# A change to a kernel

A Trainium2 kernel in raw Bass. Each change is traced through the code before it is run; then its result is given, and at the end why.

## The inputs

From the reference program:

~~~python
D_MODEL = 1024
BATCH = 1
SEQ = 512
DEPTH = 2
DEC_BATCH = 1
DEC_SEQ = 256
PAST_LEN = 128
GRID_W = 64
HEAD_DIM = 64
ROPE_THETA = 10000.0
NORM_EPS = 1e-6
Q_BLOCK = 128
A_Q_HEADS = 4
A_KV_HEADS = 2
CONV_CH = 256
CONV_WIDTH = 31
C_Q_HEADS = 4
C_KV_HEADS = 2
WINDOW = 128
GLA_HEADS = 4
GLA_DK = 64
GLA_DV = 64
GLA_RANK = 16
GLA_TAU = 16.0
GLA_CHUNK = 64
N_BRANCH = 4
BRANCH_W = 256
N_EXPERTS = 16
EXPERT_FF = 1024
EC_CAPACITY = 2
PLE_DIM = 256
A_COLS = (A_Q_HEADS + 2 * A_KV_HEADS) * HEAD_DIM
B_COLS = 2 * CONV_CH
C_COLS = (C_Q_HEADS + 2 * C_KV_HEADS) * HEAD_DIM
D_COLS = GLA_HEADS * (2 * GLA_DK + 2 * GLA_DV) + 2 * GLA_RANK
G_COLS = N_BRANCH * D_MODEL
IN_COLS = A_COLS + B_COLS + C_COLS + D_COLS + G_COLS
kernel_name = 'hybrid_parallel_encoder_ec_moe'
F32 = jnp.float32
~~~

The reference program's inputs, by name, type and shape:

~~~text
x_prompt: float32 [1, 512, 1024]
x_sample: float32 [1, 256, 1024]
p_prompt: float32 [2, 1, 512, 256]
p_sample: float32 [2, 1, 256, 256]
norm_mix: float32 [2, 1024]
w_in: float32 [2, 1024, 6688]
qk_norm: float32 [2, 2, 64]
sink_logit: float32 [2, 4]
conv_dw: float32 [2, 31, 256]
conv_dw_b: float32 [2, 256]
conv_ln_g: float32 [2, 256]
conv_ln_b: float32 [2, 256]
gla_w2: float32 [2, 2, 16, 256]
gla_b2: float32 [2, 2, 256]
gla_norm: float32 [2, 64]
w_branch: float32 [2, 4, 256, 1024]
w_out: float32 [2, 1024, 1024]
norm_ffn: float32 [2, 1024]
w_router: float32 [2, 1024, 16]
w_gate_e: float32 [2, 16, 1024, 1024]
w_up_e: float32 [2, 16, 1024, 1024]
w_down_e: float32 [2, 16, 1024, 1024]
norm_ple: float32 [2, 1024]
w_ple_gate: float32 [2, 1024, 1024]
w_ple_proj: float32 [2, 256, 1024]
norm_final: float32 [1024]
~~~

## The kernel

This version passes the check below. Parts that the changes do not touch are left out, as marked.

~~~python
from contextlib import ExitStack
import concourse.bass as bass
from concourse import mybir
import numpy as np
F32 = mybir.dt.float32
F32R = mybir.dt.float32r
I32 = mybir.dt.int32
U32 = mybir.dt.uint32
ALU = mybir.AluOpType
ACT = mybir.ActivationFunctionType
AX = mybir.AxisListType
DEPTH, D, SEQ, DEC = 2, 1024, 512, 256
TOK = SEQ + DEC
NT = TOK // 128
GROUPS = [(0, SEQ // 128), (SEQ // 128, NT)]
TILE_GROUP = [GROUPS[0]] * (SEQ // 128) + [GROUPS[1]] * (DEC // 128)
KT = D // 128
HD = 64
EPS = 1e-6
UC = 2592
# ... lines 21 to 24 left out
NE, CAPP, CAPS = 16, 2 * SEQ // 16, 2 * DEC // 16
CAP = CAPP + CAPS
# ... lines 27 to 37 left out
S_P = S_E + ES * NE
# ... lines 39 to 41 left out
LAND = [(R_E[j] + ES * NE // RING + (j < 8)) * 16 for j in range(RING)]
RAW, SPLIT = 8, 4
NF, FRAW, FSPLIT = NB * D // 128, 3, 2
F_ROPE, F_Z, F_ATT, F_CONV, F_GLA, F_SCAN, F_GLB, F_TAIL = 0, 5, 7, 16, 18, 24, 25, 31
NTAP = 8
F_UNITS = [n for n in range(44) if n >= 16 or n % 2 == 0]
T_N0, T_G, T_P, T_N1 = 0, 12, 24, 30
# ... lines 49 to 55 stand in the diff
AD_P, ADPL = 12, 24
K_ID = 0
K_WM = 128
K_CUM = K_WM + 384
K_IND = K_CUM + 6 * 128
K_GM = K_IND + 2
# ... lines 62 to 69 stand in the diff
    c[:, K_WM + 256:K_WM + 384] = np.where(i[None, :] <= i[:, None], 0, -1e30)
    same = (i[:, None] // 64) == (i[None, :] // 64)
    j, q = i[:, None], i[None, :]
# ... lines 73 to 77 left out
    for n, m in enumerate(mats):
        c[:, K_CUM + n * 128:K_CUM + (n + 1) * 128] = np.asarray(m, np.float32) / 16
# ... lines 80 to 96 left out
    sp = np.concatenate([-ts, ts], 1)
# ... lines 98 to 100 left out
def build(nc, x_p, x_s, p_p, p_s, norm_mix, w_in, qk_norm, sink, conv_w, conv_b, ln_g, ln_b, gla_w2, gla_b2,
# ... lines 102 to 104 left out
    with ctx:
        def sb(name, shape, dt=F32):
            return ctx.enter_context(nc.sbuf_tensor(name, shape, dt))
        def sem(name):
            return ctx.enter_context(nc.semaphore(name))
        x_d = nc.dram_tensor("x_res", [TOK, D], F32).ap()
# ... lines 111 to 141 left out
        M0 = U0 + (NT * UC * 4 + 31) // 32 * 32
# ... lines 143 to 146 left out
        def at(name, shape, off, dt=F32):
            return nc.alloc_sbuf_tensor_at(name, shape, dt, offset=off)
# ... lines 149 to 153 left out
        rows = at("rows", [128, NT, D], U0)
        gain = at("gain", [128, D], U0 + NT * D * 4)
        pp = at("pp", [128, NT, D], U0 + (NT * D + D) * 4)
        xnb = at("xnb", [128, 2, D], U0 + (2 * NT * D + D) * 4)
# ... lines 158 to 167 left out
        gates0 = at("gates0", [128, NB, NT, 128], M0 + 4 * 8192)
        gates = (gates0, u[:, :, 2048:2560].rearrange("p t (i n) -> p i t n", n=128))
        fhi = [at(f"fhi{n}", [128, KT, 128], R0 + (4 + 2 * n) * 4096, F32R) for n in range(FSPLIT)]
        flo = [at(f"flo{n}", [128, KT, 128], R0 + (5 + 2 * n) * 4096, F32R) for n in range(FSPLIT)]
        fout = [raw[3][:, 0:TOK], at("fout1", [128, TOK], M0 + MIX)[:]]
        e_at = [H0 + 4 * 4096, H0 + 2 * KT * TOK * 4]
        def moe(name, shape, dt=F32):
            n = 4
            for v in shape[1:]:
                n *= v
            off = e_at[0]
            e_at[0] = (off + n + 31) // 32 * 32
            assert e_at[0] <= e_at[1]
# ... lines 181 to 189 stand in the diff
        lsm = moe("lsm", [128, NT])
        scores = moe("scores", [64 + NE, DEC])
        upper = moe("upper", [NE, 2, CAPP])
# ... lines 193 to 200 stand in the diff
        top = moe("top", [64 + NE, CAPP])
        topi = moe("topi", [64 + NE, CAPP], U32)
        m_at = [M0]
        def mix(name, shape, dt=F32):
# ... lines 205 to 209 left out
            assert m_at[0] <= M0 + MIX, name
            return at(name, shape, off, dt)
        q01 = mix("q01", [128, 2, TOK], F32R)
        khA = mix("khA", [128, TOK], F32R)
# ... lines 214 to 261 left out
        PS = ctx.enter_context(nc.psum_tensor("PS", [128, 8, 512], F32))
# ... lines 263 to 267 left out
        s_used = sem("s_used")
        s_xin = [sem(f"s_xin{i}") for i in range(NT)]
# ... lines 270 to 280 left out
        s_tlo = sem("s_tlo")
        s_acc = sem("s_acc")
        s_ea = sem("s_ea")
# ... lines 284 to 335 left out
        s_ga = sem("s_ga")
        s_sil = sem("s_sil")
        s_hid = sem("s_hid")
# ... lines 339 to 346 stand in the diff
        wg_f = w_gate.rearrange("l e k n -> (l e k) n")
        wu_f = w_up.rearrange("l e k n -> (l e k) n")
        wd_f = w_down.rearrange("l e k n -> (l e k) n")
# ... lines 350 to 357 left out
        def branch_units(n):
            return [k for k, (kind, m) in enumerate(T_UNITS)
                    if (kind == "AB" and m == n) or (kind == "C" and 2 * m + 1 == n)]
        def branch_bank(k):
            kind, m = T_UNITS[k]
            return PS[:, (4, 3, 5)[m] if kind == "D" else 3, :].rearrange("p (k n) -> p k n", n=256)
# ... lines 364 to 368 left out
        def branch_dst(k, part):
            kind, m = T_UNITS[k]
            if kind == "AB":
# ... lines 372 to 383 stand in the diff
            return {F_Z + 1: 2, F_CONV + 1: 4}.get(f, 6)
        def gate_evicted(l, f):
# ... lines 386 to 388 left out
        def wait_alone(eng, sem_, value):
            value = eng.to_reg(value)
            eng.wait_ge(s_cst, 16)
            eng.wait_ge(sem_, value)
        def accumulated(eng, chunks, step_, t):
            if t < NT - 1:
                eng.wait_ge(s_acc, chunks * (NT - 1) + (t + 1))
            else:
                eng.wait_ge(s_used, step_ + (1 + SPLIT))
        @block.sync
        def _(sp):
# ... lines 400 to 406 left out
            def load_x(t, l=0):
# ... lines 408 to 410 left out
                sp.dma_start(rows[:, t, :], src).then_inc(s_xin[t], 16)
            load_x(0)
            sp.dma_start(cst[:, 0:128], consts[:, 0:128]).then_inc(s_id, 16)
            load_x(1)
            for l in range(DEPTH):
                for ck in range(NCH):
# ... lines 417 to 420 left out
                    if l == 0 and ck == 0:
                        sp.dma_start(cst[:, 128:K_N], consts[:, 128:K_N]).then_inc(s_cst, 16)
# ... lines 423 to 482 left out
                def expert(e, s):
                    if s < 16:
                        fetch(s % RING, (wg_f, wu_f)[s // 4 % 2], l * (NE * D) + e * D + s % 4 * 256, 2, s // 8 * 512, 512)
                    else:
                        j = s - 16
                        fetch(s % RING, wd_f, l * (NE * FF) + e * FF + (j // 4 * 512 + j % 2 * 256), 2, j // 2 % 2 * 512, 512)
# ... lines 489 to 498 left out
                store_row(NT - 1)
                for s in range(1, 4):
# ... lines 501 to 506 stand in the diff
                    sp.wait_ge(s_lo, l * SPL + (S_E + s - RING + 1 + RAW))
                    expert(0, s)
                with sp.Fori(0, NE - 1) as e:
# ... lines 510 to 521 stand in the diff
                sp.dma_start(dst, rows[:, t, :]).then_inc(s_yo, 16)
            sp.wait_ge(s_yo, 16 * NT)
        @block.gpsimd
        def _(pool):
            def wait(s, value):
                if isinstance(value, int):
                    pool.wait_ge(s, value)
                else:
                    wait_alone(pool, s, value)
            def load_gain(row):
                pool.dma_start(gain[:], row.broadcast_to([128, D])).then_inc(s_gain, 16)
            def store_x(ed):
                for t in range(NT):
                    wait(s_ed, ed + (t + 1))
                    pool.dma_start(x_d[t * 128:(t + 1) * 128, :], rows[:, t, :]).then_inc(s_xst[t], 16)
            def stored(n):
                for t in range(NT):
                    wait(s_xst[t], n * 16)
# ... lines 540 to 545 left out
            for l in range(DEPTH):
# ... lines 547 to 550 left out
                pool.dma_start(sink_b[:], sink[bass.ds(l, 1), :].broadcast_to([128, 4])).then_inc(s_small, 16)
# ... lines 552 to 555 left out
                pool.dma_start(lng[:], ln_g[bass.ds(l, 1), :].broadcast_to([128, 256])).then_inc(s_small, 16)
                pool.dma_start(lnb[:], ln_b[bass.ds(l, 1), :].broadcast_to([128, 256])).then_inc(s_small, 16)
                pool.dma_start(gng[:], gla_norm[bass.ds(l, 1), :].broadcast_to([128, HD])).then_inc(s_small, 16)
# ... lines 559 to 562 left out
                pool.dma_start(w2b[32:33, :], gla_b2.rearrange("l n c -> l (n c)")[bass.ds(l, 1), :]).then_inc(s_small, 16)
# ... lines 564 to 566 left out
                wait(s_small, l * NSM + NSM)
                wait(s_cst, 16)
                nc.gpsimd.tensor_scalar(gqk[:, 4:6, :], gqk[:, 4:6, :], 8.0, None, ALU.mult)
                nc.gpsimd.tensor_scalar(gng[:], gng[:], 8.0, None, ALU.mult).then_inc(s_smallx, 1)
                wait(s_ea, l * AAPL + 36 + 6)
                for t in range(NT):
# ... lines 573 to 584 left out
                    if t >= 2:
                        wait(s_tC, l * NT + t - 1)
                    nc.gpsimd.tensor_tensor(rC[:, t % 2], twice(c1), twice(c2), ALU.add)
                    pool.drain().then_inc(s_rC, 1)
                wait(s_tA, l * NT + NT)
                wait(s_tC, l * NT + NT)
                nc.gpsimd.memset(zT[:], 0.0).then_inc(s_zpad, 1)
                wait(s_ob, l * NT + NT)
# ... lines 593 to 596 left out
                for g in range(8):
                    G = gates[g % 2]
                    wait(s_gm[0], l * 8 + g + 1)
                    wait(s_gm[1], l * 8 + g + 1)
                    nc.gpsimd.tensor_tensor(G[:, 0], G[:, 0], G[:, 1], ALU.add).then_inc(s_ga1, 1)
                    pool.drain()
                    wait(s_gm[2], l * 8 + g + 1)
                    nc.gpsimd.tensor_tensor(G[:, 0], G[:, 0], G[:, 2], ALU.add).then_inc(s_ga2, 1)
                    pool.drain()
                    wait(s_gm[3], l * 8 + g + 1)
                    nc.gpsimd.tensor_tensor(merged[:, g, :].rearrange("p (t n) -> p t n", n=128), G[:, 0], G[:, 3],
                                            ALU.add).then_inc(s_mg, 1)
                wait(s_mg, l * 8 + 8)
                wait(s_used, l * SPL + (S_O + SPLIT))
                load_gain(norm_ffn[bass.ds(l, 1), :])
                store_x(l * ADPL + 6 + 6)
                wait(s_xn, l * 18 + 12)
                load_gain(norm_ple[bass.ds(l, 1), :])
                nc.gpsimd.memset(scores[:], -1.0).then_inc(s_scz, 1)
                stored(l * 2 + 1)
                for t in range(NT):
                    wait(s_h2[t], l * 16 + 16)
                wait(s_idx, l + 1)
                nc.gpsimd.tensor_copy(idx_g[:], idxT[:, 0:1])
# ... lines 621 to 630 stand in the diff
                                            in_offset=bass.IndirectOffsetOnAxis(ap=idx_g[:, 0:1], axis=0)
                                            ).then_inc(s_ga, 16)
# ... lines 633 to 639 stand in the diff
                    store_x(l * ADPL + AD_P + 6 + 6)
                else:
                    load_gain(norm_final.rearrange("(a d) -> a d", a=1))
        @block.scalar
        def _(act):
            A = nc.scalar.activation
            act.drain().then_inc(s_thi, 2)
            act.drain().then_inc(s_ea, 6)
            act.drain().then_inc(s_fev, 1)
            act.wait_ge(s_eps, 1)
            def hi_part(step, slot, w, landed):
                act.wait_ge(s_raw[slot], landed)
                act.wait_ge(s_used, step + 1)
                A(whi[slot % SPLIT][:, 0:w], raw[slot][:, 0:w], ACT.Copy).then_inc(s_hi, 1)
            def hi(step, j, w, rounds):
                hi_part(step, j % RAW, w, l * LAND[j % RAW] + ((rounds + j // RAW) * 16 + 16))
            def gate_hi(l, f):
                act.wait_ge(s_fraw[f % FRAW], l * (16 * len(range(f % FRAW, NF, FRAW))) + (f // FRAW * 16 + 16))
                act.wait_ge(s_fused, l * NF + f + 1)
                A(fhi[f % FSPLIT][:], raw[f % FRAW][:].rearrange("p (k n) -> p k n", n=128), ACT.Copy).then_inc(s_fhi, 1)
            def gate_out(l, f):
# ... lines 661 to 664 left out
                A(fout[f % 2], PS[:, b:b + 2, :].rearrange("p a n -> p (a n)")[:, 0:TOK], ACT.Copy).then_inc(s_fev, 1)
# ... lines 666 to 672 left out
            def t_hi(j, dst, src):
                act.wait_ge(s_tp, j + 1)
                A(dst, src, ACT.Copy).then_inc(s_thi, 1)
# ... lines 676 to 688 left out
            def u_out(l, ck, t):
# ... lines 690 to 700 left out
                A(u[:, t, ck * CW:(ck + 1) * CW], PS[:, t, 0:CW], ACT.Copy).then_inc(s_ea, 1)
            for t in range(2):
                act.wait_ge(s_xin[t], 16)
# ... lines 704 to 708 left out
            act.wait_ge(s_xin[2], 16)
# ... lines 710 to 713 left out
            act.wait_ge(s_xin[3], 16)
            norm_square(0, T_N0, 3)
            root(3)
            for l in range(DEPTH):
                norm_hi(l, T_N0, 2)
                if l == 0:
                    act.wait_ge(s_xin[4], 16)
# ... lines 721 to 723 left out
                if l == 0:
                    act.wait_ge(s_xin[5], 16)
# ... lines 726 to 815 left out
                for n in range(NT + 1):
                    buf = (E3 if n % 2 == 0 else TT)
                    old = (TT if n % 2 == 0 else E3)
                    if n < NT:
                        act.wait_ge(s_g[0], l * NT + n + 1)
                        A(zlT[0:32, :], PS[0:32, 0, 0:128], ACT.Copy).then_inc(s_g[1], 1)
# ... lines 822 to 865 left out
                for g in range(9):
# ... lines 867 to 871 left out
                    if g >= 1:
                        act.wait_ge(s_mg, l * 8 + g)
                        A(hT[0][:, g - 1, :], merged[:, g - 1, :], ACT.Copy).then_inc(s_mh, 1)
# ... lines 875 to 909 left out
                def p_out(n):
                    p_done(act, l, n)
                    act.wait_ge(s_h2[n % 6], l * 16 + 16)
                    A(pp[:, n % 6, n // 6 * 512:n // 6 * 512 + 512], PS[:, pp_bank(n), :], ACT.Copy).then_inc(s_pp1, 1)
# ... lines 914 to 918 left out
                    p_out(n)
                e_hi(2)
# ... lines 921 to 927 stand in the diff
                        if s in (3, 11):
                            c = s // 8
                            act.wait_ge(s_used, done)
                            A(sil[:, c * 512:(c + 1) * 512], PS[0:CAP, c, :], ACT.Silu).then_inc(s_sil, 1)
                        if s == 11:
# ... lines 933 to 959 stand in the diff
                    accumulated(act, l * CPL + (C_P + c), l * SPL + (S_P + 4 * c + 3), t)
                    if c == 1:
                        act.wait_ge(s_ed, l * ADPL + (AD_P + t + 1) + 6)
                    A(gsig[:, t, :], PS[:, t, :], ACT.Sigmoid).then_inc(s_ea, 1)
# ... lines 964 to 974 left out
                last = l == DEPTH - 1
# ... lines 976 to 1003 left out
        def _(dve):
            V = nc.vector
            dve.drain().then_inc(s_lo, RAW)
            dve.drain().then_inc(s_tlo, 2)
            dve.drain().then_inc(s_ed, 6)
            def lo(step, j, w, slots=RAW):
                dve.wait_ge(s_hi, step + 1)
                V.tensor_tensor(wlo[j % SPLIT][:, 0:w], raw[j % slots][:, 0:w], whi[j % SPLIT][:, 0:w].bitcast(F32),
                                ALU.subtract).then_inc(s_lo, 1)
            def gate_lo(l, f):
                dve.wait_ge(s_fhi, l * NF + f + 1)
                V.tensor_tensor(flo[f % FSPLIT][:], raw[f % FRAW][:].rearrange("p (k n) -> p k n", n=128),
                                fhi[f % FSPLIT][:].bitcast(F32), ALU.subtract).then_inc(s_flo, 1)
            def t_lo(j, dst, src, hi_part):
                dve.wait_ge(s_thi, j + 1 + 2)
                V.tensor_tensor(dst, src, hi_part.bitcast(F32), ALU.subtract).then_inc(s_tlo, 1)
            def tbank(j, n=4, w=128):
                return PS[:, 6 + j % 2, 0:n * w].rearrange("p (k n) -> p k n", n=w)
            def normalise(l3, sq, t, out):
# ... lines 1023 to 1027 left out
                V.scalar_tensor_tensor(out, rows[:, t, :], rs[:, t:t + 1], gain[:], ALU.mult,
                                       ALU.mult).then_inc(s_xn, 1)
# ... lines 1030 to 1055 left out
            for l in range(DEPTH):
# ... lines 1057 to 1061 left out
                for ck in range(NCH):
                    for n in range(4 if ck else 0):
                        lo(l * SPL + ck * 4 + n, (ck % 2) * 4 + n, 2 * CW)
                    if ck == 1:
                        dve.wait_ge(s_ea, l * AAPL + 6 + 6)
# ... lines 1067 to 1073 left out
                    if ck == 3:
                        dve.wait_ge(s_rqk, l + 1)
                        V.reciprocal(rqk[:], rqk[:])
                        for t in range(NT):
                            dve.wait_ge(s_zs, l * NT + t + 1)
                            V.tensor_tensor(u[:, t, UB:UB + 256], u[:, t, UB:UB + 256], u[:, t, UG:UG + 256],
                                            ALU.mult).then_inc(s_zr, 1)
# ... lines 1081 to 1196 left out
                for t in range(NT):
# ... lines 1198 to 1204 left out
                    V.tensor_tensor(zn[:, t % 2, :], zn[:, t % 2, :], lnb[:], ALU.add).then_inc(s_zn, 1)
# ... lines 1206 to 1210 left out
                def od_norm(a, b):
                    V.reciprocal(oss[:, a:b, :], oss[:, a:b, :])
                    dve.drain()
                    V.tensor_tensor(od4[:, a:b], od4[:, a:b], oss[:, a:b, :].unsqueeze(3).broadcast_to([128, b - a, 4, HD]),
                                    ALU.mult).then_inc(s_od, 1)
                dve.wait_ge(s_g[10], l + 1)
                dve.wait_ge(s_az, l + 1)
                for n in range(NT + 1):
                    buf = (E3 if n % 2 == 0 else TT)
                    old = (TT if n % 2 == 0 else E3)
                    if n >= 1:
                        m = n - 1
                        dve.wait_ge(s_g[6], l * NT + m + 1)
                        V.tensor_tensor(old[:, 1, :].rearrange("p (a n) -> p a n", a=2),
                                        u[:, m, KD:KD + 256].unsqueeze(1).broadcast_to([128, 2, 256]),
                                        old[:, 1, :].rearrange("p (a n) -> p a n", a=2), ALU.mult).then_inc(s_g[7], 1)
                    if n < NT:
                        dve.wait_ge(s_g[3], l * NT + n + 1)
                        V.scalar_tensor_tensor(la[:, n, :], PS[:, 1, :], 0.0, buf[:, 0, :], ALU.min,
                                               ALU.subtract).then_inc(s_g[4], 1)
# ... lines 1231 to 1302 left out
                for g in range(9):
                    if g < 8:
                        for i in range(NB):
# ... lines 1306 to 1311 left out
                            V.tensor_tensor(G, G, PS[:, 2 * i:2 * i + 2, :].rearrange("p a n -> p (a n)")[:, 0:TOK]
                                            .rearrange("p (t n) -> p t n", n=128), ALU.mult).then_inc(s_gm[i], 1)
                    lo(l * SPL + (S_G + g + 3), g + 3, 1024)
                    if g >= 1:
                        dve.wait_ge(s_mh, l * 8 + g)
                        V.tensor_tensor(hT[1][:, g - 1, :], merged[:, g - 1, :], hT[0][:, g - 1, :].bitcast(F32),
                                        ALU.subtract).then_inc(s_ml, 1)
                def out_evac(c, t):
                    accumulated(dve, l * CPL + (C_O + c), l * SPL + (S_O + 4 * c + 3), t)
                    if c == 0:
                        dve.wait_ge(s_xin[t], (2 * l + 2) * 16)
                    r = rows[:, t, c * 512:(c + 1) * 512]
                    V.tensor_tensor(r, r, PS[:, t, :], ALU.add).then_inc(s_ed, 1)
                def o_lo(j):
                    lo(l * SPL + (S_O + j), j, 1024 if j < 8 else 512)
# ... lines 1327 to 1333 stand in the diff
                p_lo(l, 1)
                o_lo(6)
                p_lo(l, 2)
# ... lines 1337 to 1356 left out
                V.tensor_tensor(lg[:], pr, bc(lmx[:], NE), ALU.subtract).then_inc(s_lm, 1)
# ... lines 1358 to 1362 left out
                V.tensor_tensor(lg[:], lg[:], bc(lmx[:], NE), ALU.mult).then_inc(s_af, 1)
# ... lines 1364 to 1377 left out
                V.tensor_copy(upper[:, 1, :], top[32:32 + NE, ::-1])
                V.tensor_scalar(upper[:, 0, :], topi[32:32 + NE, ::-1], float(DEC), None, ALU.add)
                V.tensor_copy(lower[:], topi[0:NE, :])
                V.tensor_scalar(pick[:, 0, CAPP:CAP], topi[64:64 + NE, 0:CAPS], float(SEQ), None, ALU.add)
                V.tensor_copy(pick[:, 1, CAPP:CAP], top[64:64 + NE, 0:CAPS])
                dve.drain()
                V.tensor_tensor(first[:], top[0:NE, :], upper[:, 1, :], ALU.is_ge)
                V.tensor_tensor(pick[:, 1, 0:CAPP], top[0:NE, :], upper[:, 1, :], ALU.max)
                V.tensor_copy(pick[:, 0, 0:CAPP], upper[:, 0, :])
                dve.drain()
                V.copy_predicated(pick[:, 0, 0:CAPP], first[:].bitcast(I32), lower[:])
# ... lines 1389 to 1395 stand in the diff
                    lo(l * SPL + (S_E + n), n, 1024, RING)
# ... lines 1397 to 1403 stand in the diff
                            c = s // 8
                            dve.wait_ge(s_used, l * SPL + e * ES + (S_E + s + 1 + SPLIT))
                            dve.wait_ge(s_sil, l * 32 + e * 2 + (c + 1))
                            h = sil[:, c * 512:(c + 1) * 512]
                            V.tensor_tensor(h, h, PS[0:CAP, 2 + c, :], ALU.mult).then_inc(s_hid, 1)
                        if s == 11:
# ... lines 1410 to 1424 stand in the diff
                    dve.wait_ge(s_ea, l * AAPL + (AA_P + 6 * c + t + 1 + 6))
                    if 6 * c + t >= P_DVE:
                        dve.wait_ge(s_pp1, l * P_ACT + 6 * c + t - P_DVE + 1)
                    V.tensor_tensor(gsig[:, t, :], gsig[:, t, :], pp[:, t, c * 512:(c + 1) * 512], ALU.mult)
                    dve.drain()
                    r = rows[:, t, c * 512:(c + 1) * 512]
                    V.tensor_tensor(r, r, gsig[:, t, :], ALU.add).then_inc(s_ed, 1)
# ... lines 1432 to 1440 left out
                last = l == DEPTH - 1
# ... lines 1442 to 1463 left out
        def _(pe):
# ... lines 1465 to 1467 left out
            def transposes(j, b, blocks, free, np_=128, w=128):
                sm_, v = free
                pe.wait_ge(sm_, v)
                for n, x in enumerate(blocks):
                    m = nc.tensor.transpose(PS[:, 6 + b, n * np_:(n + 1) * np_], x, ident[0:np_, 0:np_])
                m.then_inc(s_tp, 1)
            def norm_t(l, n, j0, t, src, plain=False):
                pe.wait_ge(s_xn, l * 18 + (n * 6 + t + 1))
                for c in range(2):
                    j = j0 + 2 * t + c
                    if plain and j - 2 >= j0:
                        free = (s_thi, l * TPL + (j - 1) + 2)
                    else:
                        free = (s_tlo, l * TLL + lo_count(j - 2) + 2)
                    transposes(j, c, [src[:, k * 128:(k + 1) * 128] for k in range(4 * c, 4 * c + 4)], free)
# ... lines 1483 to 1522 left out
            for l in range(DEPTH):
# ... lines 1524 to 1535 left out
                pe.wait_ge(s_ea, l * AAPL + 36 + 6)
# ... lines 1537 to 1564 left out
                for n in range(50):
# ... lines 1566 to 1577 left out
                    if 1 <= n <= 48:
# ... lines 1579 to 1585 left out
                        for k in range(nk):
                            mm = nc.tensor.transpose(PS[:, 2 + m % 2, k * 128:(k + 1) * 128],
                                                     P[:, m % 2, k * 128:(k + 1) * 128], ident)
                        mm.then_inc(s_pt, 1)
                    if n >= 2:
# ... lines 1591 to 1596 left out
                        for k in range(nk):
                            mm = nc.tensor.matmul(PS[:, 4 + (m // 4) % 2, h * HD:(h + 1) * HD],
# ... lines 1599 to 1615 left out
                def branch_transposes(k):
# ... lines 1617 to 1619 left out
                    for h in range(2):
                        for n, x in enumerate(branch_src(k, h)):
                            mm = nc.tensor.transpose(out[:, n, h * 128:(h + 1) * 128], x, ident)
# ... lines 1623 to 1625 left out
                for n in range(NT + 1):
# ... lines 1627 to 1644 left out
                    if n >= 1:
                        for k in range(4):
                            mm = nc.tensor.matmul(PS[:, 0, 128 + 2 * k:130 + 2 * k], la[:, m, k * 128:(k + 1) * 128],
# ... lines 1648 to 1655 left out
                    if n >= 1:
# ... lines 1657 to 1660 left out
                        for c in range(2):
                            cr = slice(64 * c, 64 * c + 64)
                            for d in range(2):
                                for h in range(4):
                                    mm = nc.tensor.matmul(
# ... lines 1666 to 1668 left out
                        mm.then_inc(s_g[8], 1)
# ... lines 1670 to 1674 left out
                for n in range(NT + 1):
                    m = n - 1
                    if n < NT:
# ... lines 1678 to 1681 left out
                        for b, k in ((0, 1), (1, 0)):
                            for d in range(2):
                                mm = nc.tensor.matmul(PS[:, b, d * 256:(d + 1) * 256], cum[3 * d + k],
                                                      la[:, n, d * 256:(d + 1) * 256], start=True, stop=True)
                        mm.then_inc(s_h[0], 1)
# ... lines 1687 to 1689 left out
                    if n >= 1:
# ... lines 1691 to 1694 left out
                        for par in range(2):
                            g = slice(64 * par, 64 * par + 64)
                            for k in range(4):
                                mm = nc.tensor.matmul(PS[:, par, k * 128:(k + 1) * 128],
                                                      TT[g, 1, k * 128:(k + 1) * 128], TT[g, 0, k * 128:(k + 1) * 128],
                                                      start=True, stop=True)
                        mm.then_inc(s_h[6], 1)
# ... lines 1702 to 1705 left out
                    if n >= 1:
# ... lines 1707 to 1712 left out
                        for par in range(2):
                            g = slice(64 * par, 64 * par + 64)
                            for p in range(2):
                                h = 2 * p + par
                                ob = PS[:, (5, 2)[par], p * HD:(p + 1) * HD]
                                for d in range(2):
                                    k = 2 * d + p
                                    mm = nc.tensor.matmul(ob, att[:, par, k * 128:(k + 1) * 128],
                                                          u[:, m, VD + h * HD:VD + (h + 1) * HD],
                                                          start=d == 0, stop=False, skip_group_check=True)
                                for d in range(2):
                                    k = 2 * d + p
                                    for c in range(2):
# ... lines 1726 to 1728 left out
                                        mm = nc.tensor.matmul(
# ... lines 1730 to 1733 left out
                        mm.then_inc(s_h[8], 1)
                    if n < NT:
# ... lines 1736 to 1738 left out
                        for b in (1, 2, 0):
                            if b == 0 and n >= 1:
                                pe.wait_ge(s_h[9], l * NT + n)
                            for k in range(4):
                                mm = nc.tensor.transpose(PS[:, 2 + b, k * 128:(k + 1) * 128],
                                                         E3[:, b, k * 128:(k + 1) * 128], ident)
                        mm.then_inc(s_h[3], 1)
# ... lines 1746 to 1751 left out
                for g in range(8):
                    pe.wait_ge(s_lo, l * SPL + (S_G + g + 1 + RAW))
                    w = [x[g % SPLIT][:].rearrange("p (k n) -> p k n", n=128) for x in (whi, wlo)]
                    for i in range(NB):
                        if g >= 1:
                            pe.wait_ge(s_gm[i], l * 8 + g)
                        elif i < 3:
                            pe.wait_ge(s_tlo, l * TLL + (T_G + (9, 11, 12)[i] + 2))
# ... lines 1760 to 1766 left out
                def p_t(t):
                    transposes(None, t % 2, [prow[:, t, k * 128:(k + 1) * 128] for k in range(2)],
                               (s_tlo, l * TLL + lo_count(T_P + t - 2) + 2))
                def p_product(n):
                    c, t = n // 6, n % 6
                    if n in (0, 6):
                        pe.wait_ge(s_lo, l * SPL + (S_PP + 2 * c + 2 + RAW))
# ... lines 1774 to 1780 stand in the diff
                    for k in range(2):
                        m = product(PS[:, pp_bank(n), :], (oT[0][:, k, s], oT[1][:, k, s]),
                                    (whi[2 * c + k][:, 0:512], wlo[2 * c + k][:, 0:512]), k == 0, k == 1)
# ... lines 1784 to 1790 stand in the diff
                         release)
                def out_tile(t):
                    for j in range(5, 8):
                        out_step(j, [t], t == NT - 1)
                def router(t):
                    pe.wait_ge(s_thi, l * TPL + (T_N1 + 2 * t + 2 + 2))
                    for k in range(KT):
                        mm = nc.tensor.matmul(PS[:, 0, t * NE:(t + 1) * NE], h2t[t % 4][:, k, :],
                                              wr[:, k, :], start=k == 0, stop=k == KT - 1)
                    mm.then_inc(s_rt, 1)
                def norm1_t(t):
                    norm_t(l, 1, T_N1, t, h2b[:, t, :], True)
# ... lines 1803 to 1820 left out
                pe.wait_ge(s_tlo, l * TLL + lo_count(T_P + 5) + 2)
# ... lines 1822 to 1829 left out
                for t in range(NT):
                    b, o = (3, t) if t < 4 else (2, t - 4)
                    mm = nc.tensor.transpose(PS[0:NE, b, o * 128:(o + 1) * 128], lg[:, t, :], ident)
                mm.then_inc(s_aft, 1)
                for n in range(4, 12):
                    p_product(n)
                wait_alone(pe, s_pick, l + 1)
# ... lines 1837 to 1843 stand in the diff
                               (s_thi, l * TPL + (T_E + c - 1 + 2)), CAP)
                def expert_steps(e, s0, n, bank, x, k0, first, last):
                    for j in range(n):
                        pe.wait_ge(s_lo, l * SPL + e * ES + (S_E + s0 + j + 1 + RAW))
                        w = [cols(x_[(s0 + j) % SPLIT], 2, 512) for x_ in (whi, wlo)]
                        for k in range(2):
                            kk = k0 + 2 * j + k
                            m = product(PS[0:CAP, bank, :], (x[0][:, kk, :], x[1][:, kk, :]), (w[0][:, k, :], w[1][:, k, :]),
# ... lines 1852 to 1881 stand in the diff
                    norm_t(l, 2, T_N2, t + 2, xnb[:, t % 2, :])
                norm_t(l, 2, T_N2, 5, xnb[:, 1, :])
                pe.wait_ge(*normed(l, T_N2, 5))
# ... lines 1885 to 1888 left out
                if l < DEPTH - 1:
                    for t in range(2):
                        norm_t(l + 1, 0, T_N0, t, xnb[:, t, :])
# ... lines 1892 to 1919 left out
~~~

## The check

Each version is built for the chip and then run in the instruction-level simulator with its race detector on. The run must end, and the outputs must be finite and agree with the reference within bounds. A version can fail by a data race, a semaphore race, a deadlock, NaN or inf, wrong values, a read of memory that it has not written, or a refusal by the build. The simulator fills memory that was never written with NaN and refuses most reads of bytes that still belong to an earlier tile.

## Change 1, to the kernel above

~~~diff
--- before.py
+++ after.py
@@ -49,7 +49,7 @@
 T_UNITS = [("AB", 0), ("AB", 1), ("C", 0), ("AB", 2), ("AB", 3), ("C", 1), ("AB", 4), ("AB", 5), ("C", 2),
            ("D", 0), ("D", 1), ("D", 2)]
 T_E = T_N1 + 12
-T_N2 = T_E + 4 * NE + 2
+T_N2 = T_E + 4 * NE
 TPL = T_N2 + 12
 C_O, C_P, CPL = 6, 8, 10
 AA_P, AAPL = 36, 48
@@ -62,8 +62,11 @@
 K_RA = K_GM + 512
 K_RC = K_RA + 2 * 4 * HD
 K_N = K_RC + 2 * 4 * HD
+K_TOK = K_N
+K_ALL = K_TOK + TOK
 def shape_constants():
-    c = np.zeros((128, K_N), np.float32)
+    c = np.zeros((128, K_ALL), np.float32)
+    c[:, K_TOK:K_ALL] = np.arange(TOK)
     i = np.arange(128)
     c[:, K_ID:K_ID + 128] = np.eye(128)
     c[:, K_WM:K_WM + 128] = np.where(i[None, :] >= i[:, None], 0, -1e30)
@@ -181,9 +184,15 @@
             return at(name, shape, off, dt)
         xe = moe("xe", [CAP, D])
         xeT = [moe(f"xeT{n}", [128, KT, CAP], F32R) for n in range(2)]
+        e_sil = e_at[0]
         sil = moe("sil", [CAP, FF])
+        e_hid = e_at[0]
         hidT = [moe(f"hidT{n}", [128, KT, CAP], F32R) for n in range(2)]
         ye = moe("ye", [CAP, D])
+        token = moe("token", [CAP, TOK])
+        hot = moe("hot", [CAP, TOK], F32R)
+        yhi = at("yhi", [CAP, D], e_hid, F32R)
+        ylo = at("ylo", [CAP, D], e_sil, F32R)
         e_at[:] = [M0 + 4 * 8192 + NT * 512 * 4, END]
         lg = moe("lg", [128, NT, NE])
         lmx = moe("lmx", [128, NT])
@@ -193,8 +202,9 @@
         lower = moe("lower", [NE, CAPP])
         first = moe("first", [NE, CAPP])
         pick = moe("pick", [NE, 2, CAP])
-        idxT = moe("idxT", [CAP, NE + 1], U32)
+        idxT = moe("idxT", [CAP, NE], U32)
         gateT = moe("gateT", [CAP, NE])
+        idx_l = moe("idx_l", [CAP, 1])
         idx_g = moe("idx_g", [CAP, 1], U32)
         idx_s = moe("idx_s", [CAP, 1], U32)
         e_at[:] = [U0 + (2 * NT * D + 3 * D) * 4, M0]
@@ -339,8 +349,9 @@
         s_y = sem("s_y")
         s_sca = sem("s_sca")
         s_pin = sem("s_pin")
-        s_ppm, s_pp0, s_pp1 = sem("s_ppm"), sem("s_pp0"), sem("s_pp1")
+        s_unit, s_taken, s_pp1 = sem("s_unit"), sem("s_taken"), sem("s_pp1")
         s_yo = sem("s_yo")
+        s_tok = sem("s_tok")
         w_in_f = w_in.rearrange("l k n -> (l k) n")
         w_br_f = w_branch.rearrange("l b k n -> (l b k) n")
         w_out_f = w_out.rearrange("l k n -> (l k) n")
@@ -372,12 +383,13 @@
                 return urblk[:, m, 0:2, part, :]
             return urblk[:, 2 * m:2 * m + 2, 2 if kind == "C" else 3, part, :]
         P_DVE, P_ACT = 3, 9
+        BACK = [(0, 0), (1, 0), (0, 1), (1, 1), (2, 0), (2, 1), (3, 0), (3, 1), (4, 0), (4, 1), (5, 0), (5, 1)]
         def pp_bank(n):
             return (1, 4, 5)[n % 3]
         def p_done(eng, l, n):
             c, t = n // 6, n % 6
             if t < NT - 1:
-                eng.wait_ge(s_ppm, (2 * l + c) * (NT - 1) + t + 1)
+                eng.wait_ge(s_unit, l * 22 + c * (NT - 1) + t + 1)
             else:
                 eng.wait_ge(s_used, l * SPL + S_PP + 2 * c + 2 + SPLIT)
         def gate_bank(f):
@@ -501,6 +513,7 @@
                     sp.wait_ge(s_lo, l * SPL + (S_PP + s + 1 + RAW))
                     expert(0, s)
                 sp.wait_ge(s_rt, l * NT + NT)
+                sp.dma_start(token[:], consts[0:CAP, K_TOK:K_ALL]).then_inc(s_tok, 16)
                 for s in range(4, RAW):
                     expert(0, s)
                 for s in range(RING, ES):
@@ -510,12 +523,12 @@
                     for s in range(ES):
                         sp.wait_ge(s_lo, l * SPL + e * ES + (S_E + ES + s - RING + 1 + RAW))
                         expert(e + 1, s)
+                sp.wait_ge(s_sca, l * 240 + 240)
+                for t in range(NT):
+                    sp.dma_start(rows[:, t, :], x_d[t * 128:(t + 1) * 128, :]).then_inc(s_xin[t], 16)
                 for j in range(8):
                     sp.wait_ge(s_lo, l * SPL + (S_P + j - RING + 1 + RAW))
                     fetch(j, wpg_f, l * D + j % 4 * 256, 2, j // 4 * 512, 512)
-                sp.wait_ge(s_sca, l * 256 + 256)
-                for t in range(NT):
-                    sp.dma_start(rows[:, t, :], x_d[t * 128:(t + 1) * 128, :]).then_inc(s_xin[t], 16)
             for t in range(NT):
                 sp.wait_ge(s_xn, DEPTH * 18 + t + 1)
                 dst = y_p[0, t * 128:(t + 1) * 128, :] if t < 4 else y_s[0, (t - 4) * 128:(t - 3) * 128, :]
@@ -621,10 +634,10 @@
                 pool.drain()
                 pool.indirect_dma_start(out=xe[:], out_offset=None, in_=h2_d,
                                         in_offset=bass.IndirectOffsetOnAxis(ap=idx_g[:, 0:1], axis=0)).then_inc(s_ga, 16)
-                with pool.Fori(0, NE) as e:
+                with pool.Fori(0, NE - 1) as e:
                     nc.gpsimd.tensor_copy(idx_s[:], idxT[:, bass.ds(e, 1)])
                     wait(s_tp, l * TPL + e * 4 + (T_E + 2))
-                    wait(s_ga, l * (17 * 16) + e * 16 + 16)
+                    wait(s_ga, l * (16 * 16) + e * 16 + 16)
                     nc.gpsimd.tensor_copy(idx_g[:], idxT[:, bass.ds(e + 1, 1)])
                     pool.drain()
                     pool.indirect_dma_start(out=xe[:], out_offset=None, in_=h2_d,
@@ -633,7 +646,7 @@
                     wait(s_y, l * 32 + e * 2 + 2)
                     pool.indirect_dma_start(out=x_d, out_offset=bass.IndirectOffsetOnAxis(ap=idx_s[:, 0:1], axis=0),
                                             in_=ye[:], in_offset=None, compute_op=ALU.add).then_inc(s_sca, 16)
-                    wait(s_sca, l * 256 + e * 16 + 16)
+                    wait(s_sca, l * 240 + e * 16 + 16)
                 wait(s_xn, l * 18 + 18)
                 if l < DEPTH - 1:
                     load_gain(norm_mix[l + 1:l + 2, :])
@@ -921,7 +934,7 @@
                 e_hi(3)
                 for c in range(2):
                     t_hi(l * TPL + (T_E + c), xeT[0][:, 4 * c:4 * c + 4, :], tbank(c, 4, CAP))
-                with act.Fori(0, NE) as e:
+                def expert_act(e, last):
                     for s in range(ES):
                         done = l * SPL + e * ES + (S_E + s + 1 + SPLIT)
                         j = l * TPL + e * 4 + (T_E + 2)
@@ -933,27 +946,34 @@
                             t_hi(j, hidT[0][:, 0:4, :], tbank(0, 4, CAP))
                         if s == 17:
                             t_hi(j + 1, hidT[0][:, 4:8, :], tbank(1, 4, CAP))
-                        if s == 19:
+                        if s == 19 and not last:
                             t_hi(j + 2, xeT[0][:, 0:4, :], tbank(0, 4, CAP))
-                        if s == 21:
+                        if s == 21 and not last:
                             t_hi(j + 3, xeT[0][:, 4:8, :], tbank(1, 4, CAP))
                         if s in (21, 23):
                             c = (s - 21) // 2
                             wait_alone(act, s_used, done)
-                            A(ye[:, c * 512:(c + 1) * 512], PS[0:CAP, 4 + c, :], ACT.Copy,
-                              scale=gateT[:, bass.ds(e, 1)]).then_inc(s_y, 1)
+                            if last:
+                                A(yhi[:, c * 512:(c + 1) * 512], PS[0:CAP, 4 + c, :], ACT.Copy,
+                                  scale=gateT[:, NE - 1:NE]).then_inc(s_y, 1)
+                            else:
+                                A(ye[:, c * 512:(c + 1) * 512], PS[0:CAP, 4 + c, :], ACT.Copy,
+                                  scale=gateT[:, bass.ds(e, 1)]).then_inc(s_y, 1)
                         n = (s + 4) % RING
                         hi_part(l * SPL + e * ES + (S_E + s + 4), n, 1024,
                                 l * LAND[n] + e * 32 + (R_E[n] * 16 + 16 + (s + 4) // RING * 16))
+                with act.Fori(0, NE - 1) as e:
+                    expert_act(e, False)
+                expert_act(NE - 1, True)
                 warm(ACT.Sqrt)
                 for t in range(2):
-                    act.wait_ge(s_xin[t], (2 * l + 3) * 16)
+                    act.wait_ge(s_taken, l * 15 + P_DVE + 2 * t + 2)
                     norm_square(l, T_N2, t)
                     root(t)
                 for t in range(NT):
                     norm_hi(l, T_N2, t)
                     if t + 2 < NT:
-                        act.wait_ge(s_xin[t + 2], (2 * l + 3) * 16)
+                        act.wait_ge(s_taken, l * 15 + P_DVE + 2 * t + 6)
                         norm_square(l, T_N2, t + 2)
                         root(t + 2)
                 def gate(c, t):
@@ -1327,7 +1347,7 @@
                 def p_out(n):
                     p_done(dve, l, n)
                     dve.wait_ge(s_h2[n], l * 16 + 16)
-                    V.tensor_copy(pp[:, n, 0:512], PS[:, pp_bank(n), :]).then_inc(s_pp0, 1)
+                    V.tensor_copy(pp[:, n, 0:512], PS[:, pp_bank(n), :]).then_inc(s_taken, 1)
                 o_lo(4)
                 o_lo(5)
                 p_lo(l, 0)
@@ -1389,7 +1409,7 @@
                 dve.drain().then_inc(s_pick, 1)
                 dve.wait_ge(s_pickt, l + 1)
                 V.tensor_copy(idxT[:, 0:NE], PS[0:CAP, 0, 0:NE])
-                V.tensor_copy(idxT[:, NE:NE + 1], PS[0:CAP, 0, 0:1])
+                V.tensor_copy(idx_l[:], PS[0:CAP, 0, NE - 1:NE])
                 V.tensor_copy(gateT[:], PS[0:CAP, 0, NE:2 * NE])
                 dve.drain().then_inc(s_idx, 1)
                 for n in range(4):
@@ -1397,7 +1417,7 @@
                 for c in range(2):
                     k = slice(4 * c, 4 * c + 4)
                     t_lo(l * TPL + (T_E + c), xeT[1][:, k, :], tbank(c, 4, CAP), xeT[0][:, k, :])
-                with dve.Fori(0, NE) as e:
+                def expert_dve(e, last):
                     for s in range(ES):
                         j = l * TPL + e * 4 + (T_E + 2)
                         if s in (7, 15):
@@ -1410,15 +1430,43 @@
                             t_lo(j, hidT[1][:, 0:4, :], tbank(0, 4, CAP), hidT[0][:, 0:4, :])
                         if s == 17:
                             t_lo(j + 1, hidT[1][:, 4:8, :], tbank(1, 4, CAP), hidT[0][:, 4:8, :])
-                        if s == 19:
+                        if s == 19 and not last:
                             t_lo(j + 2, xeT[1][:, 0:4, :], tbank(0, 4, CAP), xeT[0][:, 0:4, :])
-                        if s == 21:
+                        if s == 12 and last:
+                            dve.wait_ge(s_tok, l * 16 + 16)
+                            V.tensor_scalar(hot[:], token[:], idx_l[:, 0:1], None, ALU.is_equal)
+                        if s == 21 and not last:
                             t_lo(j + 3, xeT[1][:, 4:8, :], tbank(1, 4, CAP), xeT[0][:, 4:8, :])
                         lo(l * SPL + e * ES + (S_E + s + 4), s + 4, 1024, RING)
+                with dve.Fori(0, NE - 1) as e:
+                    expert_dve(e, False)
+                expert_dve(NE - 1, True)
+                def y_lo(c):
+                    dve.wait_ge(s_y, l * 32 + 30 + c + 1)
+                    V.scalar_tensor_tensor(ylo[:, c * 512:(c + 1) * 512], PS[0:CAP, 4 + c, :], gateT[:, NE - 1:NE],
+                                           yhi[:, c * 512:(c + 1) * 512].bitcast(F32), ALU.mult, ALU.subtract
+                                           ).then_inc(s_hid, 1)
+                def add_back(n):
+                    t, c = BACK[n]
+                    dve.wait_ge(s_unit, l * 22 + 10 + n + 1)
+                    if c == 0:
+                        dve.wait_ge(s_xin[t], (2 * l + 3) * 16)
+                    r = rows[:, t, c * 512:(c + 1) * 512]
+                    V.tensor_tensor(r, r, PS[:, n % 4, :], ALU.add).then_inc(s_taken, 1)
+                y_lo(0)
+                add_back(0)
+                y_lo(1)
+                for n in range(1, 6):
+                    add_back(n)
                 norm_out(l, 2, 0)
+                add_back(6)
+                add_back(7)
                 norm_out(l, 2, 1)
                 for t in range(NT):
                     norm_lo(l, T_N2, t)
+                    if t < 2:
+                        add_back(8 + 2 * t)
+                        add_back(9 + 2 * t)
                     if t + 2 < NT:
                         norm_out(l, 2, t + 2)
                 def gated(c, t):
@@ -1774,7 +1822,7 @@
                     if n < 3:
                         pe.wait_ge(s_ed, l * ADPL + (6 + pp_bank(n) + 1 + 6))
                     elif n < 3 + P_DVE:
-                        pe.wait_ge(s_pp0, l * P_DVE + n - 3 + 1)
+                        pe.wait_ge(s_taken, l * (P_DVE + 12) + n - 3 + 1)
                     else:
                         pe.wait_ge(s_pp1, l * P_ACT + n - 3 - P_DVE + 1)
                     s = slice(t * 128, (t + 1) * 128)
@@ -1784,7 +1832,7 @@
                         if t == NT - 1:
                             m.then_inc(s_used, 1)
                     if t < NT - 1:
-                        m.then_inc(s_ppm, 1)
+                        m.then_inc(s_unit, 1)
                 def out_step(j, tiles, release):
                     step(l * SPL + (S_O + j), j % 4, 512, 2 * (j % 4), tiles, j % 4 == 0, j % 4 == 3,
                          (lambda t: (s_gm[t // 2], l * 8 + 8)) if j < 4 else (lambda t: (s_ed, l * ADPL + (t + 1 + 6))),
@@ -1837,7 +1885,7 @@
                 for n in range(2):
                     mm = nc.tensor.transpose(PS[0:CAP, 0, n * NE:(n + 1) * NE], pick[:, n, :], ident[0:NE, 0:NE])
                 mm.then_inc(s_pickt, 1)
-                pe.wait_ge(s_ga, l * (17 * 16) + 16)
+                pe.wait_ge(s_ga, l * (16 * 16) + 16)
                 pe.wait_ge(s_idx, l + 1)
                 for c in range(2):
                     transposes(None, c, [xe[:, k * 128:(k + 1) * 128] for k in range(4 * c, 4 * c + 4)],
@@ -1852,30 +1900,50 @@
                                         first and j == 0 and k == 0, last and j == n - 1 and k == 1)
                         m.then_inc(s_used, 1)
                 pe.wait_ge(s_pp1, l * P_ACT + P_ACT)
-                with pe.Fori(0, NE) as e:
+                def expert_pe(e, last):
                     tl = l * TLL + e * 4 + (T_E - 12 + 2 + 2)
                     pe.wait_ge(s_tlo, tl)
                     for c in range(2):
                         expert_steps(e, 8 * c, 4, c, xeT, 0, True, True)
                         if c == 1:
-                            pe.wait_ge(s_hid, l * 32 + e * 2 + 1)
+                            pe.wait_ge(s_hid, l * 34 + e * 2 + 1)
                             transposes(None, 0, [sil[:, k * 128:(k + 1) * 128] for k in range(4)], (s_tlo, tl), CAP)
                         expert_steps(e, 8 * c + 4, 4, 2 + c, xeT, 0, True, True)
                     pe.wait_ge(s_tlo, tl + 1)
                     expert_steps(e, 16, 2, 4, hidT, 0, True, False)
-                    pe.wait_ge(s_hid, l * 32 + e * 2 + 2)
+                    pe.wait_ge(s_hid, l * 34 + e * 2 + 2)
                     transposes(None, 1, [sil[:, k * 128:(k + 1) * 128] for k in range(4, 8)], (s_tlo, tl), CAP)
                     expert_steps(e, 18, 2, 5, hidT, 0, True, False)
-                    pe.wait_ge(s_ga, l * (17 * 16) + e * 16 + 32)
-                    transposes(None, 0, [xe[:, k * 128:(k + 1) * 128] for k in range(4)], (s_tlo, tl + 1), CAP)
+                    if not last:
+                        pe.wait_ge(s_ga, l * (16 * 16) + e * 16 + 32)
+                        transposes(None, 0, [xe[:, k * 128:(k + 1) * 128] for k in range(4)], (s_tlo, tl + 1), CAP)
                     pe.wait_ge(s_tlo, tl + 2)
                     expert_steps(e, 20, 2, 4, hidT, 4, False, True)
-                    transposes(None, 1, [xe[:, k * 128:(k + 1) * 128] for k in range(4, 8)], (s_tlo, tl + 2), CAP)
+                    if not last:
+                        transposes(None, 1, [xe[:, k * 128:(k + 1) * 128] for k in range(4, 8)], (s_tlo, tl + 2), CAP)
                     expert_steps(e, 22, 2, 5, hidT, 4, False, True)
+                with pe.Fori(0, NE - 1) as e:
+                    expert_pe(e, False)
+                expert_pe(NE - 1, True)
+                def back(n):
+                    t, c = BACK[n]
+                    pe.wait_ge(s_hid, l * 34 + 32 + c + 1)
+                    if n >= 4:
+                        pe.wait_ge(s_taken, l * 15 + P_DVE + n - 4 + 1)
+                    for k, y in enumerate((yhi, ylo)):
+                        mm = nc.tensor.matmul(PS[:, n % 4, :], hot[:, t * 128:(t + 1) * 128], y[:, c * 512:(c + 1) * 512],
+                                              start=k == 0, stop=k == 1)
+                    mm.then_inc(s_unit, 1)
                 def g_free(c):
                     return lambda t: (s_ea, l * AAPL + (AA_P + 6 * (c - 1) + t + 1 + 6))
-                for t in range(2):
-                    norm_t(l, 2, T_N2, t, xnb[:, t, :])
+                for n in range(8):
+                    back(n)
+                norm_t(l, 2, T_N2, 0, xnb[:, 0, :])
+                back(8)
+                back(9)
+                norm_t(l, 2, T_N2, 1, xnb[:, 1, :])
+                back(10)
+                back(11)
                 for t in range(3):
                     pe.wait_ge(*normed(l, T_N2, t))
                     chunk(l * SPL + S_P, 512, g_free(0), [t], False)
~~~

### Trace

1. Hunks in order.
- `T_N2` drops by 2, so `TPL` does too.
- Constants gain 768 columns `K_TOK:K_ALL`.
- New tiles: `token`, `hot`, `yhi` at `e_hid`, `ylo` at `e_sil`; `idxT` narrows to 16 columns; `idx_l` is new.
- `s_ppm`, `s_pp0` become `s_unit`, `s_taken`; `s_tok` is new.
- `BACK` lists twelve (tile, half) pairs; `p_done` uses stride 22.
- SP: a `token` load; the `rows` reload moves before the S_P fetches and waits on `s_sca` 240.
- Pool: 15 loop trips; `s_ga` stride 256, `s_sca` stride 240.
- ACT: 15 looped experts and one unrolled, which writes `yhi`; `norm_square` waits on `s_taken`.
- DVE: `hot`, `idx_l`, `y_lo`, `add_back`.
- PE: expert 15 unrolled, `back(n)` into banks 0 to 3, `s_hid` stride 34.

2. Transpose counts. Before the loop there are 2, each looped expert adds 4, and the last adds 2 (the `xe` ones are guarded): 2 + 60 + 2 = 64 = 4 * NE. `T_N2` agrees. `TLL` and `lo_count` are left out, so their agreement is not visible.

3. Space. CAP is 64 + 32 = 96. The region from `H0 + 4 * 4096` to `H0 + 2 * KT * TOK * 4` is 49152 - 16384 = 32768 bytes. Sum: `xe` 4096, `xeT` 6144, `sil` 4096, `hidT` 6144, `ye` 4096, `token` 3072, `hot` 3072, in all 30720. It fits with 2048 bytes spare.

4. Gathers and scatters. One gather precedes the loop and 15 are in it, so 16 * 16 = 256 on `s_ga`. The last trip e = 14 copies `idxT[:, 15]`, in bounds. Scatters: 15 * 16 = 240. Expert 14 asks for `s_y` at 30, and the last expert brings it to 32 per layer, matching `l * 32`. These close.

5. Can the moved reload deadlock? SP waits for `s_sca` 240 before fetching S_P weights. Its loop has by then fetched expert 15 (e + 1 for e = 14). Scatter 14 needs `s_y` 30 and gather 15, neither of which depends on S_P. ACT in expert 15 at s = 20 waits for S_P data, which follows the scatter. No cycle. The reload itself reads `x_d` after all 15 scatters have landed, and `rows` was stored before (`stored(l * 2 + 1)`).

6. `hot`. `token` waits for `s_tok`; `idx_l` is written before `s_idx`. The comparison gives 0 or 1, exact in F32R. `hot` is written on DVE in expert 15 at s = 12, before `y_lo` increments `s_hid`, on which `back` waits. PE's reads of `hot` are ordered.

7. `yhi` against `hidT`. `hidT[0]` is [128, 8, 96], 384 bytes per k, starting at `e_hid`. `yhi[:, 0:512]` covers bytes 0 to 2047, so k = 0 to 4 whole and part of k = 5. ACT writes it at s = 21 after `wait_alone(act, s_used, done)`, with done naming step 21. Who still reads those bytes? PE next runs `expert_steps(e, 22, 2, 5, hidT, 4, False, True)`: kk = 4 + 2 * j + k, so step 22 reads `hidT[0]` at k = 4 and 5. Its only wait is `s_lo` at S_E + 22 + 1 + RAW, supplied by DVE's `lo` at s = 18. Does another ACT wait cover step 22? The `hi_part` at s = 20 waits for S_E + 25, which is step 20 used (SPLIT is 4). Nothing makes the ACT write wait for step 22. Bytes 1536 to 2047 on partitions 0 to 95 are written by ACT while PE may be reading them: a data race in expert 15 of layer 0. The second half, at s = 23, waits for step 23 and is safe.

8. `ylo` lies exactly over `sil`. The last reads of `sil` are PE's transposes before steps 18; `y_lo(0)` waits on `s_y`, which ACT raises after step 21. Ordered. The `y_lo` read of bank 4 follows step 21, while PE is in bank 5; no bank conflict there.

9. `s_taken` by row. Per layer DVE adds 3 (`p_out`) and then 12, so 15. `BACK` begins (0,0), (1,0), (0,1), (1,1). ACT for t = 0 waits for `l * 15 + P_DVE + 2 * t + 2`, i.e. 5 in layer 0: n = 0 and n = 1 taken. Those are the left halves of tiles 0 and 1. The right half of tile 0 is n = 2, which needs count 6. `norm_square(l, T_N2, 0)` is thus released while `add_back(2)` may still be writing `rows[:, 0, 512:1024]`. Its body is left out, but a square for a row norm needs the whole row, and the printed wait does not cover n = 2. For t = 1 the wait is 7, covering n = 0 to 3: right. For t = 2 it is 3 + 6 = 9, n = 0 to 5, with (2,1) at n = 5: right. For t = 5: 3 + 12, right. Only t = 0 is short, a second unordered pair.

10. Banks of `back`. n = 0 to 3 use banks 0 to 3 after `s_hid` from `y_lo`. Earlier ACT `Silu` reads reached DVE through `s_sil`, and DVE's multiplies precede `y_lo`. From n = 4 the wait on `s_taken` P_DVE + n - 3 means `add_back(n - 4)` is done. Closed. `s_unit`: 10 + 12 = 22 per layer, matching. `s_hid`: 32 + 2 = 34, matching.

11. Does DVE/PE order hang around the norms? PE issues `back` 0 to 7, then `norm_t` 0, which waits for `norm_out(l, 2, 0)`. DVE does adds 0 to 5 before that; `back(7)` needs only `add_back(3)`. Then `add_back(6)` and (7) are available. `back(8)`, (9) follow transposes that need `norm_out` 0; DVE issues `norm_out` 1 and `norm_lo` 0 before `add_back(8)`, and none of these needs `back(8)`. `back(10)` follows tile 1 likewise. No cycle appears.

12. Weighing. The build and the counts seem sound, and no hang is found. Two accesses lack an order: the `yhi` write against step 22's reads of `hidT[0]`, met first, and the tile 0 square against `add_back(2)`. The detector should report either regardless of timing; wrong values would come only afterwards. The forecast is a data race.

Verdict before the run: it fails with a data race (chance of passing: 4 in 100).

### Result

The version failed with a data race.

~~~text
RaceCondition: Single-core race (core 0)
WRITE(yhi_97) without proper synchronization with prior op READ(hidT0_92) which is PE instruction #6786, but this WRITE is only synchronized with PE instructions through #6784.
Prior Instruction I-13621 :  PE Matmult out=[dt.float32@PS_set+2560:[[4096, 96], [1, 512]]] in=[dt.float32r@wlo2_77_set:[[1024, 128], [1, 512]], dt.float32r@hidT0_92_set+384:[[768, 128], [1, 96]]] start_tensor_calc=False stop_tensor_calc=False tile_size=(128, 128) tile_position=(0, 0) 
Current Instruction I-3047 : ACT Activation wait:S[s_used]>=R[Activation_val_430_3043] out=[dt.float32r@yhi_97_set:[[1024, 96], [1, 512]]] in=[dt.float32@PS_set+2048:[[4096, 96], [1, 512]], 0, dt.float32@gateT_108_set+15:[[16, 96], [1, 1]], 0] func=ActivationFunctionType.Copy  update:S[s_y]++1
~~~

## Trying a fix

Step 7: I-3047 is the `yhi` left-half write; I-13621, PE #6786, is step 22 reading `hidT0` at k = 4 (`+384`), beyond ordered #6784. Mended likewise: step 9's square; bank 0's first S_P product before `add_back(8)`; `norm_lo`, likely over operands of `back(8)` to `back(11)`.

~~~diff
--- before.py
+++ after.py
@@ -953,5 +953,5 @@
                         if s in (21, 23):
                             c = (s - 21) // 2
-                            wait_alone(act, s_used, done)
+                            wait_alone(act, s_used, done + 1 if last and c == 0 else done)
                             if last:
                                 A(yhi[:, c * 512:(c + 1) * 512], PS[0:CAP, 4 + c, :], ACT.Copy,
@@ -968,5 +968,5 @@
                 warm(ACT.Sqrt)
                 for t in range(2):
-                    act.wait_ge(s_taken, l * 15 + P_DVE + 2 * t + 2)
+                    act.wait_ge(s_taken, l * 15 + P_DVE + t + 3)
                     norm_square(l, T_N2, t)
                     root(t)
@@ -1463,9 +1463,8 @@
                 add_back(7)
                 norm_out(l, 2, 1)
+                for n in range(8, 12):
+                    add_back(n)
                 for t in range(NT):
                     norm_lo(l, T_N2, t)
-                    if t < 2:
-                        add_back(8 + 2 * t)
-                        add_back(9 + 2 * t)
                     if t + 2 < NT:
                         norm_out(l, 2, t + 2)
@@ -1937,12 +1936,8 @@
                 def g_free(c):
                     return lambda t: (s_ea, l * AAPL + (AA_P + 6 * (c - 1) + t + 1 + 6))
-                for n in range(8):
+                for n in range(12):
                     back(n)
-                norm_t(l, 2, T_N2, 0, xnb[:, 0, :])
-                back(8)
-                back(9)
-                norm_t(l, 2, T_N2, 1, xnb[:, 1, :])
-                back(10)
-                back(11)
+                for t in range(2):
+                    norm_t(l, 2, T_N2, t, xnb[:, t, :])
                 for t in range(3):
                     pe.wait_ge(*normed(l, T_N2, t))
~~~

Waiting for step 22 protects k = 4 and 5; step 23 reads later bytes. Its weights were split at s = 18, so the wait adds no cycle. The square waits for count 6, then 7. All twelve additions precede `norm_lo`, which frees bank 0 and the operands; `back(11)` needs only `add_back(7)`. Counts and space stay. The left-out scratch of `norm_square` and the norm helpers remain the risk. Chance of passing: 77 in 100.

The patched version passed the check.

The pass confirms that no race is reported and the outputs agree; the patched version was not run on a chip. Waiting for step 22 cures the reported fault. The other three hunks were not run alone: the square's rests on printed counts, while bank 0 and `norm_lo` rest partly on the left-out `chunk`, `normed` and `norm_lo`. Given up: `back(8)` to `back(11)` between the transposes, and their additions between the norms.

## Why change 1 failed

The rule comes from the message: a write needs an order after every earlier read of its bytes by another engine. The wait that a copy needs for its own input, here bank 4 after step 21, need not give that order when another tile's bytes are the destination: for the right half, the wait for step 23 does.

Before the change the same wait sufficed as far as step 22 is concerned, because every expert wrote `ye`, which shares no bytes with `hidT`.

A chip is exposed too (not run): the Trainium skill's architecture page says engines run in parallel and unsynchronised access to the same memory is a real hazard. If step 22 stalls on its weights, it can read `yhi` in place of part of `hidT[0]`.

The trace in hindsight. The forecast was right, and step 7 decided it: pair and step match the message, whose read, `hidT[0]` at k = 4, lies in step 7's byte range.

Step 9's second fault holds in the waits, though no run reported it; `norm_square` is left out. The patched version waits for `add_back(2)`.

Step 12's "Two accesses lack an order" is likely too few. Step 10 asked only what `back` must wait for before it writes a bank, not what the next writer of that bank must wait for. In the failing version `g_free(0)` waits in layer 0 on `s_ea` for AA_P - 6 + t + 1 + 6 = 37 + t, which says nothing of `add_back(8)` reading bank 0. `chunk` and `normed` are left out, so this stays likely. Step 6's "PE's reads of `hot` are ordered" looks only at the write before those reads: in the failing version `norm_lo(l, T_N2, 0)` stands before `add_back(8)` and does not wait for `back(8)` to `back(11)`, so if it writes over `hot`, `yhi` or `ylo`, as the try suspects, those reads lack an order too. The place of its output is left out, so this also stays likely. The patched version puts all twelve additions before `norm_lo`.

The first result tested neither step 2 nor step 11. The patched version ran to the end, which bears out the counts of step 2; it reorders the `back` and norm lines of step 11, so that order stays untested.

To carry over. When a new tile is laid over an older one, find, on each engine, the last instruction that reads or writes each overlapped byte, and check that the new write is ordered after it, by its own wait or through others, not merely after the instruction that produced its own input.
